# A change to a kernel

A Trainium2 kernel in Tile. Each change is traced through the code before it is run; then its result is given, and at the end why.

## The inputs

From the reference program:

~~~python
D_MODEL = 1024
BATCH = 1
SEQ = 256
DEPTH = 2
N_MIXERS = 4
HEAD_DIM = 64
N_HEADS = D_MODEL // HEAD_DIM
ROPE_THETA = 10000.0
RMS_EPS = 1e-6
NEG_INF = -1e30
ATTN_QBLOCK = 128
MOBA_BLOCK = 256
MOBA_TOPK = 3
MOBA_QCHUNK = 32
MLA_HEADS = N_HEADS
MLA_Q_LORA = 3 * D_MODEL // 8
MLA_KV_LORA = D_MODEL // 4
MLA_NOPE = HEAD_DIM
MLA_ROPE = HEAD_DIM // 2
MLA_V = HEAD_DIM
DIL_GROUPS = ((128, 1), (512, 4), (2048, 16))
DIL_HEADS = N_HEADS
DIL_BLOCK = 128
SB_HEADS = N_HEADS
SB_QBLOCK = 128
D_FF = ((8 * D_MODEL // 3 + 255) // 256) * 256
CONV_WIDTH = 3
CHUNK = 64
N_MIXERS_2 = 2
POOL_WINDOWS = (2, 4, 8, 16)
POOL_GROUPS = len(POOL_WINDOWS)
POOL_GW = D_MODEL // POOL_GROUPS
N_HEADS_2 = 16
HEAD_DIM_2 = D_MODEL // N_HEADS_2
LEFT_CHUNKS = 8
BAND_CHUNKS = LEFT_CHUNKS + 1
BAND = BAND_CHUNKS * CHUNK
REL_CLIP = 256
D_FF_2 = 2816
CONV_W = 3
N_A = (DEPTH + 1) // 2
N_B = DEPTH // 2
EPS = 1e-6
_drawn_inputs = setup_inputs
def setup_inputs(seed=0):
    out = dict(first_inputs(seed))
    for name, value in second_inputs(seed + 1).items():
        if name != "x":
            out[name + "_2"] = value
    return out
def setup_inputs(seed=0):
    import zlib
    import numpy as np
    out = dict(_drawn_inputs(seed))
    spreads = {}
    factors = {'norm_mix': 4.531,
     'b_q_norm': 8.0,
     'b_kv_norm': 8.0,
     'ffn_conv_b': 3.134,
     'mix_norm_2': 3.622,
     'ffn_norm_2': 3.356,
     'pool_b_2': 2.757,
     'attn_q_norm_2': 8.0,
     'attn_k_norm_2': 8.0,
     'attn_rel_bias_2': 5.712,
     'ffn_conv_b_2': 4.837}
    for name, (base, spread) in spreads.items():
        noise = np.random.default_rng([zlib.crc32(name.encode()), seed]).standard_normal(out[name].shape)
        drawn = base * np.exp(spread * noise) if base else spread * noise
        out[name] = jnp.asarray(drawn.astype(out[name].dtype))
    for name, factor in factors.items():
        out[name] = (out[name] * factor).astype(out[name].dtype)
    return out
~~~

## The kernel

This version passes the check below. Parts that the changes do not touch are left out, as marked.

~~~python
from contextlib import ExitStack
import numpy as np
import concourse.bass as bass
import concourse.bacc as bacc
import concourse.tile as tile
from concourse import mybir
from concourse.bass_utils import run_bass_kernel_spmd
F32 = mybir.dt.float32
F32R = mybir.dt.float32r
I32 = mybir.dt.int32
AF = mybir.ActivationFunctionType
OP = mybir.AluOpType
P = 128
S = 256
D = 1024
KD = D // P
DFF = 2816
NH = 16
QL, KVL, KR = 384, 256, 32
POOL_W = (2, 4, 8, 16)
EPS = 1e-6
NEG = -1e30
CH = 2048
SEED = 1597463007.0
def _cols_rope(base, g):
    return [
        base + h * 64 + half * 32 + 16 * quad + i
        for h in range(4 * g, 4 * g + 4) for quad in range(2) for half in range(2) for i in range(16)
    ]
def _mla_slot_head(g, s):
    return 4 * g + (0, 2, 1, 3)[s]
def weight_chunks(t):
    out = []
    def out_proj(w):
        for k in range(0, D, 512):
            for c in range(0, D, 512):
                out.append(w[k : k + 512, c : c + 512])
    def qkv(w, order):
        for g in range(4):
            out.append(w[:, order(0, g)])
            out.append(w[:, order(1024, g)])
            out.append(w[:, 2048 + 256 * g : 2304 + 256 * g])
    def down(w):
        for c in range(0, D, 256):
            for k in range(0, DFF, 1024):
                out.append(w[k : k + 1024, c : c + 256])
    def down_wide(w):
        for c in range(0, D, 512):
            for k in range(0, DFF, 512):
                out.append(w[k : k + 512, c : c + 512])
    def ffn(gate, up, dn, last=False):
        for c in range(0, DFF, 256):
            out.append(gate[:, c : c + 256])
            out.append(up[:, c : c + 256])
        (down_wide if last else down)(dn)
# ... lines 56 to 63 left out
    rope = []
# ... lines 65 to 85 left out
def pack_weights(t):
    pieces = weight_chunks(t)
    w = np.zeros((len(pieces), P, CH), np.float32)
    for c, a in enumerate(pieces):
        kt = a.shape[0] // P
        w[c, :, : kt * a.shape[1]] = a.reshape(kt, P, a.shape[1]).transpose(1, 0, 2).reshape(P, -1)
    return w
G_MIX0, G_MIX1, G_FFN0, G_FFN1, G_FIN, G_MIX20, G_MIX21, G_FFN20, G_FFN21 = (8 * i for i in range(9))
C_CONV = 72
C_QN = C_CONV + 4 * 4 * 22
C_KVN = C_QN + 3
C_PB = C_KVN + 2
C_PS = C_PB + 8
C_GQ = C_PS + 8
C_GK = C_GQ + 1
NPV = C_GK + 1
def pack_params(t):
    v = np.zeros((NPV, P), np.float32)
    def put(c, a):
        a = a.reshape(-1, P)
        v[c : c + a.shape[0]] = a
    for c, a in zip(
        range(0, 72, 8),
        (t["norm_mix"][0], t["norm_mix"][1], t["norm_ffn"][0], t["norm_ffn"][1], t["norm_final"],
         t["mix_norm_2"][0], t["mix_norm_2"][1], t["ffn_norm_2"][0], t["ffn_norm_2"][1]),
    ):
        put(c, a)
    for li in range(4):
        sfx, j = ("", li) if li < 2 else ("_2", li - 2)
        for n in range(3):
            put(C_CONV + (li * 4 + n) * 22, t["ffn_conv_w" + sfx][j][n])
        put(C_CONV + (li * 4 + 3) * 22, t["ffn_conv_b" + sfx][j])
    put(C_QN, t["b_q_norm"][0])
    put(C_KVN, t["b_kv_norm"][0])
    put(C_PB, t["pool_b_2"][0])
    put(C_PS, t["pool_scale_2"][0])
    for c, a in ((C_GQ, t["attn_q_norm_2"][0]), (C_GK, t["attn_k_norm_2"][0])):
        v[c, :64] = a
        v[c, 64:] = a
    return np.ascontiguousarray(v.T)
def pack_bias(t):
    tab = t["attn_rel_bias_2"][0]
    q = np.arange(P)[:, None]
    b = np.zeros((NH, P, 384), np.float32)
    b[:, :, :128] = tab[:, q - np.arange(128)[None, :] + 256]
    b[:, :, 128:] = tab[:, q + 128 - np.arange(256)[None, :] + 256]
    return np.ascontiguousarray(b.reshape(8, 2, P, 384).transpose(0, 2, 1, 3).reshape(8, P, 768))
K_ID, K_MASK, K_C, K_S, K_CM, K_SM = 0, 128, 512, 768, 1024, 1280
NK = 1536
def constants():
    k = np.zeros((P, NK), np.float32)
    k[:, K_ID : K_ID + 128] = np.eye(P, dtype=np.float32)
    q = np.arange(P)[:, None]
    k[:, K_MASK : K_MASK + 128] = np.where(np.arange(128)[None, :] <= q, 0.0, NEG)
    k[:, K_MASK + 128 : K_MASK + 384] = np.where(np.arange(256)[None, :] <= q + 128, 0.0, NEG)
    pos = np.arange(S, dtype=np.float32)
    def tables(dim):
        inv = np.float32(10000.0) ** (-np.arange(0, dim, 2, dtype=np.float32) / np.float32(dim))
        ang = (pos[:, None] * inv[None, :].astype(np.float32)).astype(np.float32)
        return np.cos(ang).T.astype(np.float32), np.sin(ang).T.astype(np.float32)
    sign = np.where(np.arange(P) % 32 < 16, -1.0, 1.0).astype(np.float32)[:, None]
    c, s = tables(64)
    f = 16 * (np.arange(P) // 32 % 2) + np.arange(P) % 16
    k[:, K_C : K_C + S] = c[f]
    k[:, K_S : K_S + S] = s[f] * sign
    c, s = tables(32)
    f = np.arange(P) % 16
    k[:, K_CM : K_CM + S] = c[f]
    k[:, K_SM : K_SM + S] = s[f] * sign
    t = np.zeros((4, S, S), np.float32)
    for i, w in enumerate(POOL_W):
        for tt in range(S):
            n = min(tt + 1, w)
            t[i, tt + 1 - n : tt + 1, tt] = np.float32(1.0) / np.float32(n)
            t[i, tt, tt] -= np.float32(1.0)
    pool = np.zeros((P, 4, 384), np.float32)
    pool[:, :, :256] = t[:, :128].transpose(1, 0, 2)
    pool[:, :, 256:] = t[:, 128:, 128:].transpose(1, 0, 2)
    return k, pool.reshape(P, 1536)
class Prep:
    def __init__(self, net, gain):
        self.net, self.gain = net, gain
        self.u, self.sq = [], []
    def tile(self, k, x):
        n, nc = self.net, self.net.nc
        if k % 2 == 0:
            self.t = n.big("u", F32R)
        t, j = self.t, k % 2
        nc.scalar.activation(t[:, j], x, AF.Copy, scale=self.gain(k))
        nc.vector.scalar_tensor_tensor(t[:, j + 2], x, self.gain(k), t[:, j].bitcast(F32), op0=OP.mult, op1=OP.subtract)
        self.u.append((t[:, j], t[:, j + 2]))
    def square(self, k, x, pool=False):
        n, nc = self.net, self.net.nc
        sq = n.tmp("sq", S, tag="sq", bufs=8)
        if pool and k < 6:
            nc.gpsimd.tensor_tensor(sq, x, x, OP.mult)
        else:
            nc.scalar.activation(sq, x, AF.Square)
        if k == 1:
            acc = n.tmp("acc", S, tag="acc", bufs=2)
            nc.gpsimd.tensor_tensor(acc, self.sq[0], sq, OP.add)
            self.sq = [acc]
        elif 1 < k < 6:
            nc.gpsimd.tensor_tensor(self.sq[0], self.sq[0], sq, OP.add)
        else:
            self.sq.append(sq)
        if k == 7:
            acc, a, b = self.sq
            nc.vector.tensor_tensor(a, a, b, OP.add)
            nc.vector.tensor_tensor(acc, acc, a, OP.add)
            self.sq = [acc]
    def stats(self):
        n, nc = self.net, self.net.nc
        s = n.col_sums([self.sq])
        v = n.col("v")
        nc.vector.tensor_scalar(v[:, :2], s, 1.0 / D, EPS, op0=OP.mult, op1=OP.add)
        self.r = n.rsqrt(v[:, :2], long=True)
    def rows(self):
        self.R = self.net.bcast([self.r[:, 0:1], self.r[:, 1:2]])
class Net:
    def __init__(self, ctx, tc, shapes, xd, wd, pd, bd, kd, td, od):
        self.nc, self.tc, self.shapes = tc.nc, tc, shapes
        self.xd, self.wd, self.pd, self.bd, self.kd, self.td, self.od = xd, wd, pd, bd, kd, td, od
        pool = lambda name, **kw: ctx.enter_context(tc.tile_pool(name=name, **kw))
        self.cp = pool("const", bufs=1)
        self.wp = pool("wp", bufs=3)
        self.ap = pool("act", bufs=18)
        self.tp = pool("tmp", bufs=2)
        self.sp = pool("small", bufs=4)
        self.ps = pool("psum", bufs=1, space=bass.MemoryType.PSUM)
        self.n = self.shared = 0
        self.loaded = self.split = self.used = 0
        self.raw, self.parts, self.heads_l, self.lows = {}, {}, [], []
    def name(self, s):
        self.n += 1
        return f"{s}{self.n}"
    def big(self, s, dt=F32):
        return self.ap.tile([P, 4, S], dt, name=self.name(s), tag="big")
    def tmp(self, s, w=512, tag="tmp", bufs=4, dt=F32):
        return self.tp.tile([P, w], dt, name=self.name(s), tag=tag, bufs=bufs)
    def col(self, s, w=16, long=False):
        return self.sp.tile([P, w], F32, name=self.name(s), tag="lcol" if long else "col", bufs=8 if long else 24)
    def bank(self, tag):
        return self.ps.tile([P, 512], F32, name=self.name(tag), tag=tag, bufs=PSUM_BUFS[tag])
    def gain(self, c):
        return lambda k: self.pv[:, c + k : c + k + 1]
    @staticmethod
    def two(r):
        return r.unsqueeze(1).to_broadcast([r.shape[0], 2, S])
    @staticmethod
    def pair(t):
        return t.rearrange("p (a b) -> p a b", a=2)
    def fetch(self, upto):
        while self.loaded < min(upto, len(self.shapes)):
            c = self.loaded
            kt, cols = self.shapes[c]
            raw = self.wp.tile([P, CH], F32, name=f"raw{c}", tag="raw", bufs=3)
            n = kt * cols
            for a in ([slice(0, n)] if c else [slice(0, n // 2), slice(n // 2, n)]):
                self.nc.sync.dma_start(raw[:, a], self.wd[c, :, a])
            self.raw[c] = raw
            self.loaded += 1
    def want_split(self, c):
        if c >= len(self.shapes) or c < self.split:
            return
        assert c == self.split
        self.split += 1
        nc, n = self.nc, self.shapes[c][0] * self.shapes[c][1]
        raw = self.raw.pop(c)
        h = self.wp.tile([P, CH], F32R, name=f"wh{c}", tag="wh", bufs=3)
        l = self.wp.tile([P, CH], F32R, name=f"wl{c}", tag="wl", bufs=3)
        v = lambda t: t[:, :n].rearrange("p (k c) -> p k c", k=self.shapes[c][0])
        self.parts[c] = (v(h), v(l))
        half = n // 2
        mid = n - 256 * self.shared
        def low_part(eng, a, b):
            if a < b:
                eng.tensor_tensor(l[:, a:b], raw[:, a:b], h[:, a:b].bitcast(F32), OP.subtract)
        for i, a in enumerate((slice(0, half), slice(half, n))):
            def low(i=i):
                if i:
                    low_part(nc.gpsimd, mid, n)
                    low_part(nc.vector, half, mid)
                    self.fetch(c + 4)
                else:
                    low_part(nc.vector, 0, half)
            def high(a=a, low=low):
                nc.scalar.activation(h[:, a], raw[:, a], AF.Copy)
                self.lows.append((c, low))
            self.heads_l.append((c, high))
    def tick(self):
        low = self.lows.pop(0)[1] if self.lows else None
        if self.heads_l:
            self.heads_l.pop(0)[1]()
        if low:
            low()
    def weights(self):
        c = self.used
        self.used += 1
        self.want_split(c)
        while any(x[0] <= c for x in self.heads_l) or any(x[0] <= c for x in self.lows):
            self.tick()
        self.want_split(c + 1)
        self.want_split(c + 2)
        return self.parts.pop(c)
    def mm3(self, out, a, b, start, stop):
        mm = self.nc.tensor.matmul
        mm(out, a[0], b[0], start=start, stop=False)
        mm(out, a[0], b[1], start=False, stop=False)
        mm(out, a[1], b[0], start=False, stop=stop)
    def lin(self, out, w, j, u, k0=0, start=True, stop=True, mid=None):
        kt = w[0].shape[1]
        c = slice(128 * j, min(128 * j + 128, w[0].shape[2]))
        mm = self.nc.tensor.matmul
        for k in range(kt):
            mm(out, w[0][:, k, c], u[k0 + k][0], start=start and k == 0, stop=False)
            mm(out, w[0][:, k, c], u[k0 + k][1], start=False, stop=False)
        if mid:
            mid()
        for k in range(kt):
            mm(out, w[1][:, k, c], u[k0 + k][0], start=False, stop=stop and k == kt - 1)
    def lin2(self, out, w, u, feed=None):
        mm = self.nc.tensor.matmul
        for k in range(8):
            if feed:
                feed(k)
            for j in range(2):
                o, c = out[j], slice(128 * j, 128 * j + 128)
                mm(o, w[0][:, k, c], u[k][0], start=k == 0, stop=False)
                mm(o, w[0][:, k, c], u[k][1], start=False, stop=False)
                mm(o, w[1][:, k, c], u[k][0], start=False, stop=k == 7)
    def lin_tok(self, out, w, cols, u, tt, k0=0, start=True, stop=True, wk=0, kt=None):
        kt = kt or w[0].shape[1]
        for k in range(kt):
            self.mm3(out, [x[:, tt * P : tt * P + P] for x in u[k0 + k]],
                     [x[:, wk + k, cols] for x in w], start and k == 0, stop and k == kt - 1)
    def col_sums(self, groups):
        s = self.bank("pp")
        for n, parts in enumerate(groups):
            for tt in range(2):
                for i, a in enumerate(parts):
                    self.nc.tensor.matmul(s[:, 2 * n + tt : 2 * n + tt + 1], a[:, tt * P : tt * P + P], self.one,
                                          start=i == 0, stop=i == len(parts) - 1)
        return s[:, : 2 * len(groups)]
    def rsqrt(self, v, long=False):
        nc, n = self.nc, v.shape[1]
        y, a = self.col("y", long=long)[:, :n], self.col("a")[:, :n]
        nc.vector.tensor_scalar(y.bitcast(I32), v.bitcast(I32), -0.5, SEED, op0=OP.mult, op1=OP.add)
        for _ in range(3):
            nc.vector.scalar_tensor_tensor(a, y, -0.5, y, op0=OP.mult, op1=OP.mult)
            nc.vector.tensor_tensor(a, a, v, OP.mult)
            nc.vector.scalar_tensor_tensor(y, a, 1.5, y, op0=OP.add, op1=OP.mult)
        return y
    def bcast(self, cols):
        p = self.bank("pp")
        for tt in range(2):
            self.nc.tensor.matmul(p[:, tt * P : tt * P + P], cols[tt].to_broadcast([P, P]), self.ident, start=True, stop=True)
        r = self.tmp("R", S, tag="R", bufs=4)
        self.nc.scalar.activation(r, p[:, :S], AF.Copy)
        return r
    def ffn(self, li, x, pre, act, nxt=None, feed=None):
        nc = self.nc
        cv = lambda n, f: self.pv[:, C_CONV + (li * 4 + n) * 22 + f : C_CONV + (li * 4 + n) * 22 + f + 1]
        u, h, low = pre.u, [], []
        for p in range(11):
            g = self.pad[p % 2]
            t, hh = self.tmp("t"), self.tmp("hh")
            def gated():
                if p:
                    nc.vector.tensor_tensor(g[:, :, 2:], self.pair(pg), self.two(pre.R), OP.mult)
                else:
                    for j in range(2):
                        nc.vector.tensor_tensor(g[:, j, 2:], pg[j], pre.R, OP.mult)
                for j in range(2):
                    nc.scalar.activation(t[:, j * S : j * S + S], g[:, j, 2:], AF.Identity, bias=cv(3, 2 * p + j), scale=cv(2, 2 * p + j))
            w = self.weights()
            if p:
                self.shared = 0
                pg = self.bank("mm")
                self.lin(pg[:, :S], w, 0, u)
# ... lines 366 to 406 left out
        for i in range(4):
            po = [self.bank("mm"), self.bank("sc")]
            for c in range(3):
                w = self.weights()
                for j in range(2):
# ... lines 412 to 415 left out
                    if c == 2:
                        xi = x[i // 2][:, 2 * (i % 2) + j]
                        nc.vector.tensor_tensor(xi, po[j][:, :S], xi, OP.add)
                        nxt.tile(2 * i + j, xi)
                        nxt.square(2 * i + j, xi)
    def turn_back(self, x, i):
        if i == 0:
            self.xt = [self.big("xt").rearrange("p a b -> p (a b)") for _ in range(2)]
        tt, half = i // 2, i % 2
        p = self.bank("pp")
        for k in range(4):
            self.nc.tensor.transpose(p[:, k * P : k * P + P], x[half][:, k, tt * P : tt * P + P], self.ident)
        self.nc.scalar.activation(self.xt[tt][:, half * 512 : half * 512 + 512], p, AF.Copy)
    def down_tok(self, h, low):
        nc = self.nc
        for half in range(2):
# ... lines 432 to 447 left out
        ps = self.bank("sc")
# ... lines 449 to 462 left out
    def divide(self, n):
        nc = self.nc
        s, ls = self.at[n]
        nc.vector.reciprocal(ls[:, 2:4], ls[:, :2])
        for b, c in enumerate(BLOCKS):
            eng = nc.gpsimd if b else nc.vector
            eng.tensor_scalar(s[:, c], s[:, c], ls[:, 2 + b : 3 + b], None, op0=OP.mult)
    def turn(self, n):
        nc = self.nc
        s = self.at[n][0]
        pp = self.bank("pp")
        for b in range(3):
            nc.tensor.transpose(pp[:, b * P : b * P + P], s[:, b * P : b * P + P], self.ident)
        pt = self.tmp("pt", 384, tag="pt", bufs=4)
        if n % 2:
            nc.scalar.activation(pt, pp[:, :384], AF.Copy)
        else:
            nc.vector.tensor_copy(pt, pp[:, :384])
        self.at[n] = pt
    def weigh(self, i):
        nc = self.nc
        pv = self.bank("pv")
# ... lines 485 to 497 left out
    def step(self, n):
        low = None
        if n >= 5 and n % 2:
            low = self.weigh((n - 5) // 2)
        if 3 <= n < NH + 3:
            self.turn(n - 3)
        if n < NH:
            self.scores(n)
        if low:
            low()
        if 1 <= n < NH + 1:
            self.divide(n - 1)
    STEPS = NH + 4
    def new_attention(self, shared):
        self.shared = shared
        self.at, self.o, self.v = {}, [], []
    def values(self, u, r):
        nc = self.nc
        w = self.weights()
        p = self.bank("mm")
        v = self.ap.tile([P, 2, S], F32, name=self.name("v"), tag="v", bufs=4)
        for tt in range(2):
            self.lin_tok(p[:, tt * S : tt * S + S], w, slice(0, 256), u, tt)
            self.tick()
            if tt == 0:
                yield
        for tt in range(2):
            nc.scalar.activation(v[:, tt], p[:, tt * S : tt * S + S], AF.Copy, scale=r[:, tt : tt + 1])
        self.v.append(v)
        yield
# ... lines 528 to 540 left out
    def out_second(self, x, nxt):
        for c in range(2):
# ... lines 543 to 545 left out
            for i in range(2):
                po = self.bank("mm")
                for j in range(2):
                    self.lin(po[:, j * S : j * S + S], w, 2 * i + j, self.o, 4)
                    if c == 0:
                        self.tick()
                xi = x[c][:, 2 * i : 2 * i + 2]
                self.nc.vector.tensor_tensor(xi, self.pair(po), xi, OP.add)
                for f in (nxt.tile, lambda k, a: nxt.square(k, a, True)):
                    for j in range(2):
                        f(4 * c + 2 * i + j, xi[:, j])
    @staticmethod
    def chain(*gens):
        for g in gens:
            yield from g
    def run(self, g, n=100):
        for _ in range(n):
            if next(g, self) is self:
                return
    def grouped(self, proj, x, nxt):
        self.run(proj(0))
        n = 0
        for g in range(1, 4):
            q = proj(g)
            for i in range(4):
                self.run(q, 1)
                self.step(n)
                n += 1
                if i % 2:
                    self.run(q, 1)
            self.run(q)
        q = self.out_first(x)
        while n < self.STEPS:
            self.step(n)
            n += 1
            self.run(q, 1)
        self.run(q)
        self.out_second(x, nxt)
    def rope(self, p, c, s):
        nc = self.nc
        a, b = self.tmp("ra"), self.tmp("rb")
        nc.vector.stream_shuffle(b, p, SWAP)
        nc.vector.tensor_tensor(self.pair(a), self.pair(p), self.two(c), OP.mult)
        nc.gpsimd.tensor_tensor(self.pair(b), self.pair(b), self.two(s), OP.mult)
        return a, b
    def moba(self, x, pre, nxt):
        nc = self.nc
        self.new_attention(2)
        qks = {}
        cr = sr = None
        def proj(g):
            nonlocal cr, sr
            qk = qks[g] = self.big("qk")
            late = []
            def turn(p, n):
                a, b = self.rope(p, cr, sr)
                late.append(lambda: nc.vector.tensor_tensor(qk[:, 2 * n : 2 * n + 2], self.pair(a), self.pair(b), OP.add))
            w = self.weights()
            for n in range(2):
                p = self.bank("mm")
                for j in range(2):
                    self.lin(p[:, j * S : j * S + S], w, j, pre.u, mid=None if g else {(0, 1): pre.stats, (1, 0): pre.rows}.get((n, j)))
                    self.tick()
                    if late:
                        late.pop()()
                    if j == 0:
                        if (g, n) == (0, 1):
                            cr, sr = (self.tmp("rope", S, tag="R", bufs=4) for _ in range(2))
                            nc.gpsimd.tensor_tensor(cr, self.k[:, K_C : K_C + S], pre.R, OP.mult)
                            nc.gpsimd.tensor_tensor(sr, self.k[:, K_S : K_S + S], pre.R, OP.mult)
                            turn(p0, 0)
                        yield
                if n == 0:
                    w = self.weights()
                    p0 = p
                if (g, n) != (0, 0):
                    turn(p, n)
                yield
            vs = self.values(pre.u, pre.r)
            next(vs)
            late.pop()()
            yield
            next(vs)
            yield
        def at_head(n):
            qk, rows = qks[n // 4], slice(64 * (n % 2), 64 * (n % 2) + 64)
            return qk[rows, n // 2 % 2], qk[rows, 2 + n // 2 % 2], self.k[:, K_MASK : K_MASK + 384], 0.125
        self.at_head = at_head
        self.grouped(proj, x, nxt)
    def mla(self, x, pre, nxt):
        nc = self.nc
        self.new_attention(2)
        u = pre.u
        ct = [self.big("c").rearrange("p a b -> p (a b)") for _ in range(2)]
        c = [ct[k // 4][:, k % 4 * S : k % 4 * S + S] for k in range(6)]
        cu, ut, sq = [], [], []
        def split(k):
            if k in (0, 2, 3):
                ut.append(self.big("cu", F32R))
            t, j, g = ut[-1], int(k in (1, 4)), self.gain(C_QN)(k)
            nc.scalar.activation(t[:, j], c[k], AF.Copy, scale=g)
            nc.vector.scalar_tensor_tensor(t[:, j + 2], c[k], g, t[:, j].bitcast(F32), op0=OP.mult, op1=OP.subtract)
            cu.append((t[:, j], t[:, j + 2]))
        for i in range(3):
            w = self.weights()
            if i == 0:
                pc = [self.bank("mm")[:, :S] for _ in range(2)]
                self.lin2(pc, w, u)
                self.tick()
                self.tick()
                pre.stats()
                continue
            p = self.bank("mm")
            for j in range(2):
                n = KR if (i, j) == (2, 1) else P
                self.lin(p[:n, j * S : j * S + S], w, j, u, mid=pre.rows if (i, j) == (1, 1) else None)
                self.tick()
                if (i, j) == (1, 1):
                    for k in (0, 1):
                        nc.vector.tensor_tensor(c[k], pc[k], pre.R, OP.mult)
                        split(k)
            if i == 1:
                nc.vector.tensor_tensor(self.pair(ct[0][:, 512:]), self.pair(p), self.two(pre.R), OP.mult)
            else:
                nc.vector.tensor_tensor(c[4], p[:, :S], pre.R, OP.mult)
                nc.vector.tensor_tensor(c[5][:KR], p[:KR, S:], pre.R[:KR], OP.mult)
# ... lines 672 to 689 left out
        ps = []
# ... lines 691 to 701 left out
        RK = self.bcast([r[:, 2:3], r[:, 3:4]])
# ... lines 703 to 706 left out
        sc = self.col("sc", long=True)
        nc.vector.tensor_scalar(sc[:, :2], r[:, :2], 96.0 ** -0.5, None, op0=OP.mult)
        def turn_queries(a):
            ra, rb = self.rope(ps[a], cm, sm)
            nc.vector.tensor_tensor(ra, ra, rb, OP.add)
            for b in range(4):
                nc.sync.dma_start(q[2 * a + b // 2][64:96, 2 * (b % 2) : 2 * (b % 2) + 2], self.pair(ra)[32 * b : 32 * b + 32])
# ... lines 714 to 716 left out
        def heads_rows(w, t, u, j0):
            p = self.bank("mm")
            for j in range(2):
                self.lin(p[:, j * S : j * S + S], w, j0 + j, u)
                self.tick()
                if j == 0:
                    yield
            for par in range(2):
                nc.scalar.activation(t[:64, 2 * par : 2 * par + 2], self.pair(p)[64 * par : 64 * par + 64], AF.Copy)
            yield
        def nope(a):
            w = self.weights()
            for g in range(2):
                yield from heads_rows(w, q[2 * a + g], cu, 2 * g)
        def vals():
            w = self.weights()
            for g in range(4):
                p = self.bank("mm")
                v = self.ap.tile([P, 2, S], F32, name=self.name("v"), tag="v", bufs=4)
# ... lines 736 to 750 left out
        def at_head(n):
            g, s = n // 4, 2 * (n % 2) + n // 2 % 2
            return q[g][:96, s], k[g][:96, s], self.k[:, K_MASK : K_MASK + 384], sc[:, :2]
        self.at_head = at_head
        fill = self.chain(vals(), nope(1))
        first = self.out_first(x)
# ... lines 757 to 764 left out
    def pool_layer(self, x, pre, nxt):
# ... lines 766 to 771 left out
        self.shared = 4
# ... lines 773 to 795 left out
        def feed(k):
            while todo[0] and todo[0][0] <= k + 3:
                kk = todo[0].pop(0)
                T, f = tm[kk // 4][:, 384 * (kk // 2 % 2) : 384 * (kk // 2 % 2) + 384], kk % 2
                z = zt[kk // 2]
                y = self.bank("pp" if f else "sc")
                nc.tensor.matmul(y[:, :S], z[:, f * P : f * P + P], T[:, :S], start=True, stop=False)
                nc.tensor.matmul(y[:, P:S], z[:, S + f * P : S + f * P + P], T[:, S:384], start=False, stop=True)
                ys[kk] = self.tmp("y", S, tag="R", bufs=4)
                nc.scalar.activation(ys[kk], y[:, :S], AF.Identity, bias=self.bs[:, kk : kk + 1], scale=self.gain(C_PS)(kk))
                if kk == 0:
                    continue
                kk = todo[1].pop(0)
                xk = xn[kk // 4][:, kk % 4]
                nc.vector.tensor_tensor(xk, xk, ys.pop(kk), OP.add)
                nxt.tile(kk, xk)
                nxt.square(kk, xk)
            while not todo[0] and todo[1] and todo[1][0] <= k + 2:
                kk = todo[1].pop(0)
                xk = xn[kk // 4][:, kk % 4]
                nc.vector.tensor_tensor(xk, xk, ys.pop(kk), OP.add)
                nxt.tile(kk, xk)
                nxt.square(kk, xk)
        return xn, feed
    def chunk_attn(self, x, pre, nxt):
# ... lines 821 to 825 left out
        def proj(g):
# ... lines 827 to 832 left out
            for n in range(2):
# ... lines 834 to 849 left out
                for j in range(2):
                    self.lin(p[:, j * S : j * S + S], w, j, u)
                    self.tick()
                    if j == 0:
                        yield
                nc.scalar.activation(qk[:, 2 * n : 2 * n + 2], self.pair(p), AF.Copy)
                nc.scalar.activation(q2, p, AF.Square)
                yield
            vs = self.values(u, pre.r)
            next(vs)
            ss = self.bank("pp")
            for tt in range(2):
                for n in range(2):
                    for j in range(2):
                        c = tt * 8 + n * 4 + j * 2
                        nc.tensor.matmul(ss[:, c : c + 2], sq[n][:, j * S + tt * P : j * S + tt * P + P], self.sel, start=True, stop=True)
            vv = self.col("vv")
            for tt in range(2):
                nc.vector.tensor_scalar(vv[:, tt * 8 : tt * 8 + 8], ss[:, tt * 8 : tt * 8 + 8], rsq[:, tt : tt + 1], 1.0 / 64, op0=OP.mult, op1=OP.mult)
            nc.vector.tensor_scalar(vv, vv, EPS, None, op0=OP.add)
            y = self.rsqrt(vv)
            f = self.col("f")
            for tt in range(2):
                nc.vector.tensor_scalar(f[:, tt * 8 : tt * 8 + 8], y[:, tt * 8 : tt * 8 + 8], pre.r[:, tt : tt + 1], None, op0=OP.mult)
            yield
            next(vs)
            for n in range(2):
                pb = self.bank("pp")
                for j in range(2):
                    for tt in range(2):
                        c = tt * 8 + n * 4 + j * 2
                        for par in range(2):
                            nc.tensor.matmul(pb[64 * par : 64 * par + 64, j * S + tt * P : j * S + tt * P + P],
                                             f[:, c + par : c + par + 1].to_broadcast([P, 64]), self.ident, start=True, stop=True)
                nc.vector.scalar_tensor_tensor(qk[:, 2 * n : 2 * n + 2], qk[:, 2 * n : 2 * n + 2], self.pv[:, C_GQ + n : C_GQ + n + 1], self.pair(pb), op0=OP.mult, op1=OP.mult)
            for hp in (2 * g, 2 * g + 1):
                for a in range(2):
                    nc.gpsimd.memset(bias[hp][:64, a * 384 + 64 : a * 384 + 128], NEG)
                    nc.gpsimd.memset(bias[hp][:64, a * 384 + 320 : a * 384 + 384], NEG)
            yield
        def at_head(n):
            qk, rows = qks[n // 4], slice(64 * (n % 2), 64 * (n % 2) + 64)
            return qk[rows, n // 2 % 2], qk[rows, 2 + n // 2 % 2], bias[n // 2][:, n % 2 * 384 : n % 2 * 384 + 384], 1.0
        self.at_head = at_head
        self.grouped(proj, x, nxt)
    def build(self):
        nc = self.nc
        self.k = self.cp.tile([P, NK], F32, name="consts")
        self.pv = self.cp.tile([P, NPV], F32, name="params")
        xt = [self.big("xin").rearrange("p a b -> p (a b)") for _ in range(2)]
        nc.scalar.dma_start(self.k[:, K_ID : K_ID + P], self.kd[:, K_ID : K_ID + P])
        for half in range(2):
            for tt in range(2):
                c = slice(512 * half, 512 * half + 512)
                nc.sync.dma_start(xt[tt][:, c], self.xd[tt * P : tt * P + P, c])
            if half == 0:
                nc.sync.dma_start(self.pv, self.pd)
        self.fetch(2)
        nc.sync.dma_start(self.k[:, K_MASK:], self.kd[:, K_MASK:])
        self.fetch(3)
        self.ident = self.k[:, K_ID : K_ID + P]
        self.one = self.cp.tile([P, 1], F32, name="one")
        nc.vector.memset(self.one, 1.0)
        self.sel = self.cp.tile([P, 2], F32, name="sel")
        nc.vector.memset(self.sel, 0.0)
        nc.vector.memset(self.sel[:64, 0:1], 1.0)
        nc.vector.memset(self.sel[64:, 1:2], 1.0)
        self.pad = []
        for i in range(2):
            t = self.cp.tile([P, 2, S + 2], F32, name=f"pad{i}")
            nc.gpsimd.memset(t[:, :, 0:2], 0.0)
            self.pad.append(t)
        x = [self.big("x") for _ in range(2)]
        pre = [Prep(self, self.gain(c)) for c in (G_MIX0, G_FFN0, G_MIX1, G_FFN1, None, G_FFN20, G_MIX21, G_FFN21)]
        warm = self.cp.tile([P, S], mybir.dt.bfloat16, name="warm")
        nc.gpsimd.memset(warm, 0.0)
        wps = self.bank("pv")
        for _ in range(WARM):
            nc.tensor.matmul(wps[:, :S], warm[:, :P], warm, start=True, stop=True)
        nc.scalar.activation(self.sel, self.sel, AF.Copy)
        self.shared = 4
        self.want_split(0)
        ps = []
        for k in range(0, 8, 2):
            p = self.bank("mm" if k else "sc")
            for j in range(2):
                for tt in range(2):
                    nc.tensor.transpose(p[:, j * S + tt * P : j * S + tt * P + P], xt[tt][:, (k + j) * P : (k + j) * P + P], self.ident)
            ps.append(p)
        for _ in range(WARM):
            nc.tensor.matmul(wps[:, :S], warm[:, :P], warm, start=True, stop=True)
        for k in range(0, 8, 2):
            xk = x[k // 4][:, k % 4 : k % 4 + 2]
            if k < 4:
                nc.vector.tensor_copy(xk, self.pair(ps[k // 2]))
            else:
                nc.scalar.activation(xk, self.pair(ps[k // 2]), AF.Copy)
            for j in range(2):
                pre[0].tile(k + j, xk[:, j])
            if k in (2, 6):
                self.tick()
        for k in range(8):
            pre[0].square(k, x[k // 4][:, k % 4], k < 4)
        nc.vector.tensor_scalar(self.pv[:, C_GQ : C_GQ + 1], self.pv[:, C_GQ : C_GQ + 1], 0.125, None, op0=OP.mult)
        self.bs = self.cp.tile([P, 8], F32, name="bs")
        nc.vector.tensor_tensor(self.bs, self.pv[:, C_PB : C_PB + 8], self.pv[:, C_PS : C_PS + 8], OP.mult)
        self.gg = self.cp.tile([P, 8], F32, name="gg")
        nc.vector.tensor_tensor(self.gg, self.pv[:, G_FIN : G_FIN + 8], self.pv[:, G_MIX20 : G_MIX20 + 8], OP.mult)
        pre[4] = PoolPrep(self, lambda k: self.gg[:, k : k + 1])
        self.moba(x, pre[0], pre[1])
        self.ffn(0, x, pre[1], AF.Gelu, pre[2])
        self.mla(x, pre[2], pre[3])
        self.ffn(1, x, pre[3], AF.Gelu, pre[4])
        x, feed = self.pool_layer(x, pre[4], pre[5])
        self.ffn(2, x, pre[5], AF.Silu, pre[6], feed)
        self.chunk_attn(x, pre[6], pre[7])
        self.ffn(3, x, pre[7], AF.Silu)
class PoolPrep(Prep):
    def __init__(self, net, gain):
        super().__init__(net, gain)
        self.sums = [[], []]
    def square(self, k, x, pool=False):
        n, nc = self.net, self.net.nc
        for i in range(2):
            sq = n.tmp("sq", S, tag="sq", bufs=8)
            nc.scalar.activation(sq, x, AF.Square, scale=n.gain(G_FIN)(k) if i else 1.0)
            if k == 1:
                acc = n.tmp("acc", S, tag="acc", bufs=2)
                nc.gpsimd.tensor_tensor(acc, self.sums[i][0], sq, OP.add)
                self.sums[i] = [acc]
            elif 1 < k < 6:
                nc.gpsimd.tensor_tensor(self.sums[i][0], self.sums[i][0], sq, OP.add)
            else:
                self.sums[i].append(sq)
    def stats(self):
        n, nc = self.net, self.net.nc
        s = n.col_sums(self.sums)
        v, w = n.col("v"), n.col("w")
        nc.vector.tensor_scalar(v[:, 0:2], s[:, 0:2], 1.0 / D, EPS, op0=OP.mult, op1=OP.add)
        nc.vector.reciprocal(w[:, 0:2], v[:, 0:2])
        nc.vector.scalar_tensor_tensor(v[:, 2:4], s[:, 2:4], 1.0 / D, w[:, 0:2], op0=OP.mult, op1=OP.mult)
        nc.vector.tensor_scalar(v[:, 2:4], v[:, 2:4], EPS, None, op0=OP.add)
        self.r = n.rsqrt(v[:, :4], long=True)
        self.rr = n.col("rr", long=True)
        nc.vector.tensor_tensor(self.rr[:, :2], self.r[:, 0:2], self.r[:, 2:4], OP.mult)
WARM = 20
PSUM_BUFS = {"mm": 3, "sc": 2, "pp": 2, "pv": 1}
BLOCKS = (slice(0, 128), slice(128, 384))
SWAP = [(i + 16) % 32 for i in range(32)]
def kernel(**inputs):
    t = {n: np.asarray(a) for n, a in inputs.items()}
    k, pool = constants()
    arrays = {
        "x": np.ascontiguousarray(t["x"].reshape(S, D)),
        "w": pack_weights(t),
        "params": pack_params(t),
        "bias": pack_bias(t),
        "consts": k,
        "pool": pool,
    }
    shapes = [(a.shape[0] // P, a.shape[1]) for a in weight_chunks(t)]
    nc = bacc.Bacc("TRN2", target_bir_lowering=False, num_devices=1)
    args = [nc.dram_tensor(n, a.shape, F32, kind="ExternalInput").ap() for n, a in arrays.items()]
    out = nc.dram_tensor("out_0_dram", (S, D), F32, kind="ExternalOutput").ap()
    with tile.TileContext(nc) as tc, ExitStack() as ctx:
        net = Net(ctx, tc, shapes, *args, out)
        with tc.manual_schedule():
            net.build()
    r = run_bass_kernel_spmd(nc, [arrays], core_ids=[0])
    return r.results[0]["out_0_dram"].reshape(1, S, D)
~~~

## The check

Each version is built for the chip and then run in the instruction-level simulator with its race detector on. The run must end, and the outputs must be finite and agree with the reference within bounds. A version can fail by a data race, a semaphore race, a deadlock, NaN or inf, wrong values, a read of memory that it has not written, or a refusal by the build. The simulator fills memory that was never written with NaN and refuses most reads of bytes that still belong to an earlier tile. Tile gives a tile its slot at its first write; tiles of one tag take their slots in the order in which the code first writes them, while other ready work may be reordered; a deadlock over slots is found when the kernel is built.

## Change 1, to the kernel above

~~~diff
--- before.py
+++ after.py
@@ -165,15 +165,15 @@
 class Prep:
     def __init__(self, net, gain):
         self.net, self.gain = net, gain
-        self.u, self.sq = [], []
+        self.u, self.sq, self.t = {}, [], {}
     def tile(self, k, x):
         n, nc = self.net, self.net.nc
         if k % 2 == 0:
-            self.t = n.big("u", F32R)
-        t, j = self.t, k % 2
+            self.t[k // 2] = n.big("u", F32R)
+        t, j = self.t[k // 2], k % 2
         nc.scalar.activation(t[:, j], x, AF.Copy, scale=self.gain(k))
         nc.vector.scalar_tensor_tensor(t[:, j + 2], x, self.gain(k), t[:, j].bitcast(F32), op0=OP.mult, op1=OP.subtract)
-        self.u.append((t[:, j], t[:, j + 2]))
+        self.u[k] = (t[:, j], t[:, j + 2])
     def square(self, k, x, pool=False):
         n, nc = self.net, self.net.nc
         sq = n.tmp("sq", S, tag="sq", bufs=8)
@@ -235,16 +235,21 @@
     @staticmethod
     def pair(t):
         return t.rearrange("p (a b) -> p a b", a=2)
-    def fetch(self, upto):
+    def load(self, upto):
         while self.loaded < min(upto, len(self.shapes)):
             c = self.loaded
             kt, cols = self.shapes[c]
             raw = self.wp.tile([P, CH], F32, name=f"raw{c}", tag="raw", bufs=3)
             n = kt * cols
-            for a in ([slice(0, n)] if c else [slice(0, n // 2), slice(n // 2, n)]):
-                self.nc.sync.dma_start(raw[:, a], self.wd[c, :, a])
+            m = n // (4 if c < 2 else 1)
+            for a in range(0, n, m):
+                self.nc.sync.dma_start(raw[:, a : a + m], self.wd[c, :, a : a + m])
+                if c == 0:
+                    yield
             self.raw[c] = raw
             self.loaded += 1
+    def fetch(self, upto):
+        self.run(self.load(upto))
     def want_split(self, c):
         if c >= len(self.shapes) or c < self.split:
             return
@@ -256,20 +261,25 @@
         l = self.wp.tile([P, CH], F32R, name=f"wl{c}", tag="wl", bufs=3)
         v = lambda t: t[:, :n].rearrange("p (k c) -> p k c", k=self.shapes[c][0])
         self.parts[c] = (v(h), v(l))
-        half = n // 2
-        mid = n - 256 * self.shared
+        half, mid = n // 2, n - 256 * self.shared
+        quarters = c < 2
         def low_part(eng, a, b):
             if a < b:
                 eng.tensor_tensor(l[:, a:b], raw[:, a:b], h[:, a:b].bitcast(F32), OP.subtract)
-        for i, a in enumerate((slice(0, half), slice(half, n))):
-            def low(i=i):
-                if i:
+        m = n // 4 if quarters else half
+        for i, a in enumerate(range(0, n, m)):
+            def low(i=i, a=a):
+                if quarters:
+                    low_part(nc.vector if i in (1, 3) else nc.gpsimd, a, a + m)
+                    if i == 3:
+                        self.fetch(c + 4)
+                elif i:
                     low_part(nc.gpsimd, mid, n)
                     low_part(nc.vector, half, mid)
                     self.fetch(c + 4)
                 else:
                     low_part(nc.vector, 0, half)
-            def high(a=a, low=low):
+            def high(a=slice(a, a + m), low=low):
                 nc.scalar.activation(h[:, a], raw[:, a], AF.Copy)
                 self.lows.append((c, low))
             self.heads_l.append((c, high))
@@ -304,16 +314,20 @@
             mid()
         for k in range(kt):
             mm(out, w[1][:, k, c], u[k0 + k][0], start=False, stop=stop and k == kt - 1)
-    def lin2(self, out, w, u, feed=None):
+    def lin2(self, out, w, u, feed=None, late=False):
         mm = self.nc.tensor.matmul
         for k in range(8):
             if feed:
                 feed(k)
             for j in range(2):
-                o, c = out[j], slice(128 * j, 128 * j + 128)
-                mm(o, w[0][:, k, c], u[k][0], start=k == 0, stop=False)
-                mm(o, w[0][:, k, c], u[k][1], start=False, stop=False)
-                mm(o, w[1][:, k, c], u[k][0], start=False, stop=k == 7)
+                c = slice(128 * j, 128 * j + 128)
+                mm(out[j], w[0][:, k, c], u[k][0], start=k == 0, stop=False)
+                mm(out[j], w[0][:, k, c], u[k][1], start=False, stop=False)
+                if not late:
+                    mm(out[j], w[1][:, k, c], u[k][0], start=False, stop=k == 7)
+        for k in range(8 if late else 0):
+            for j in range(2):
+                mm(out[j], w[1][:, k, 128 * j : 128 * j + 128], u[k][0], start=False, stop=k == 7)
     def lin_tok(self, out, w, cols, u, tt, k0=0, start=True, stop=True, wk=0, kt=None):
         kt = kt or w[0].shape[1]
         for k in range(kt):
@@ -593,6 +607,7 @@
         self.new_attention(2)
         qks = {}
         cr = sr = None
+        ph = {}
         def proj(g):
             nonlocal cr, sr
             qk = qks[g] = self.big("qk")
@@ -600,30 +615,43 @@
             def turn(p, n):
                 a, b = self.rope(p, cr, sr)
                 late.append(lambda: nc.vector.tensor_tensor(qk[:, 2 * n : 2 * n + 2], self.pair(a), self.pair(b), OP.add))
-            w = self.weights()
             for n in range(2):
+                w = self.weights()
+                if g == 0:
+                    ph[n] = [self.bank("mm" if n else "sc")[:, :S] for _ in range(2)]
+                    self.lin2(ph[n], w, pre.u, late=n == 0)
+                    if n:
+                        pre.stats()
+                    self.tick()
+                    self.tick()
+                    continue
                 p = self.bank("mm")
                 for j in range(2):
-                    self.lin(p[:, j * S : j * S + S], w, j, pre.u, mid=None if g else {(0, 1): pre.stats, (1, 0): pre.rows}.get((n, j)))
+                    self.lin(p[:, j * S : j * S + S], w, j, pre.u)
                     self.tick()
-                    if late:
-                        late.pop()()
+                    while late:
+                        late.pop(0)()
                     if j == 0:
-                        if (g, n) == (0, 1):
-                            cr, sr = (self.tmp("rope", S, tag="R", bufs=4) for _ in range(2))
-                            nc.gpsimd.tensor_tensor(cr, self.k[:, K_C : K_C + S], pre.R, OP.mult)
-                            nc.gpsimd.tensor_tensor(sr, self.k[:, K_S : K_S + S], pre.R, OP.mult)
-                            turn(p0, 0)
                         yield
-                if n == 0:
-                    w = self.weights()
-                    p0 = p
-                if (g, n) != (0, 0):
-                    turn(p, n)
+                turn(p, n)
                 yield
             vs = self.values(pre.u, pre.r)
             next(vs)
-            late.pop()()
+            if g == 0:
+                pre.rows()
+                cr, sr = (self.tmp("rope", S, tag="R", bufs=4) for _ in range(2))
+                nc.gpsimd.tensor_tensor(cr, self.k[:, K_C : K_C + S], pre.R, OP.mult)
+                nc.gpsimd.tensor_tensor(sr, self.k[:, K_S : K_S + S], pre.R, OP.mult)
+                for n in range(2):
+                    a, b = self.tmp("ra"), self.tmp("rb")
+                    for i in range(2):
+                        c = slice(i * S, i * S + S)
+                        nc.vector.stream_shuffle(b[:, c], ph[n][i], SWAP)
+                        nc.vector.tensor_tensor(a[:, c], ph[n][i], cr, OP.mult)
+                    nc.gpsimd.tensor_tensor(self.pair(b), self.pair(b), self.two(sr), OP.mult)
+                    late.append(lambda a=a, b=b, n=n: nc.vector.tensor_tensor(qk[:, 2 * n : 2 * n + 2], self.pair(a), self.pair(b), OP.add))
+            while late:
+                late.pop(0)()
             yield
             next(vs)
             yield
@@ -896,17 +924,20 @@
         nc = self.nc
         self.k = self.cp.tile([P, NK], F32, name="consts")
         self.pv = self.cp.tile([P, NPV], F32, name="params")
-        xt = [self.big("xin").rearrange("p a b -> p (a b)") for _ in range(2)]
-        nc.scalar.dma_start(self.k[:, K_ID : K_ID + P], self.kd[:, K_ID : K_ID + P])
-        for half in range(2):
-            for tt in range(2):
-                c = slice(512 * half, 512 * half + 512)
-                nc.sync.dma_start(xt[tt][:, c], self.xd[tt * P : tt * P + P, c])
-            if half == 0:
-                nc.sync.dma_start(self.pv, self.pd)
+        x = [self.big("x") for _ in range(2)]
+        nc.scalar.dma_start(self.pv[:, :C_CONV], self.pd[:, :C_CONV])
+        first = self.load(1)
+        for k in range(0, 8, 2):
+            nc.sync.dma_start(x[k // 4][:, k % 4 : k % 4 + 2], self.xd[:, k : k + 2])
+            next(first)
+        self.run(first)
         self.fetch(2)
-        nc.sync.dma_start(self.k[:, K_MASK:], self.kd[:, K_MASK:])
+        nc.sync.dma_start(self.k[:, K_ID : K_ID + P], self.kd[:, K_ID : K_ID + P])
+        nc.sync.dma_start(self.k[:, K_C : K_C + 2 * S], self.kd[:, K_C : K_C + 2 * S])
         self.fetch(3)
+        nc.sync.dma_start(self.pv[:, C_CONV:], self.pd[:, C_CONV:])
+        nc.sync.dma_start(self.k[:, K_MASK : K_C], self.kd[:, K_MASK : K_C])
+        nc.sync.dma_start(self.k[:, K_CM:], self.kd[:, K_CM:])
         self.ident = self.k[:, K_ID : K_ID + P]
         self.one = self.cp.tile([P, 1], F32, name="one")
         nc.vector.memset(self.one, 1.0)
@@ -919,7 +950,6 @@
             t = self.cp.tile([P, 2, S + 2], F32, name=f"pad{i}")
             nc.gpsimd.memset(t[:, :, 0:2], 0.0)
             self.pad.append(t)
-        x = [self.big("x") for _ in range(2)]
         pre = [Prep(self, self.gain(c)) for c in (G_MIX0, G_FFN0, G_MIX1, G_FFN1, None, G_FFN20, G_MIX21, G_FFN21)]
         warm = self.cp.tile([P, S], mybir.dt.bfloat16, name="warm")
         nc.gpsimd.memset(warm, 0.0)
@@ -929,27 +959,20 @@
         nc.scalar.activation(self.sel, self.sel, AF.Copy)
         self.shared = 4
         self.want_split(0)
-        ps = []
+        xs = [x[k // 4][:, k % 4] for k in range(8)]
         for k in range(0, 8, 2):
-            p = self.bank("mm" if k else "sc")
             for j in range(2):
-                for tt in range(2):
-                    nc.tensor.transpose(p[:, j * S + tt * P : j * S + tt * P + P], xt[tt][:, (k + j) * P : (k + j) * P + P], self.ident)
-            ps.append(p)
-        for _ in range(WARM):
-            nc.tensor.matmul(wps[:, :S], warm[:, :P], warm, start=True, stop=True)
+                pre[0].tile(k + j, xs[k + j])
+            self.tick()
+        self.want_split(1)
+        while self.heads_l or self.lows:
+            self.tick()
+        sq = [self.tmp("sq", S, tag="sq", bufs=8) for _ in range(8)]
+        for k in range(8):
+            nc.scalar.activation(sq[k], xs[k], AF.Square)
         for k in range(0, 8, 2):
-            xk = x[k // 4][:, k % 4 : k % 4 + 2]
-            if k < 4:
-                nc.vector.tensor_copy(xk, self.pair(ps[k // 2]))
-            else:
-                nc.scalar.activation(xk, self.pair(ps[k // 2]), AF.Copy)
-            for j in range(2):
-                pre[0].tile(k + j, xk[:, j])
-            if k in (2, 6):
-                self.tick()
-        for k in range(8):
-            pre[0].square(k, x[k // 4][:, k % 4], k < 4)
+            nc.vector.tensor_tensor(sq[k], sq[k], sq[k + 1], OP.add)
+        pre[0].sq = sq[::2]
         nc.vector.tensor_scalar(self.pv[:, C_GQ : C_GQ + 1], self.pv[:, C_GQ : C_GQ + 1], 0.125, None, op0=OP.mult)
         self.bs = self.cp.tile([P, 8], F32, name="bs")
         nc.vector.tensor_tensor(self.bs, self.pv[:, C_PB : C_PB + 8], self.pv[:, C_PS : C_PS + 8], OP.mult)
@@ -992,7 +1015,7 @@
         self.r = n.rsqrt(v[:, :4], long=True)
         self.rr = n.col("rr", long=True)
         nc.vector.tensor_tensor(self.rr[:, :2], self.r[:, 0:2], self.r[:, 2:4], OP.mult)
-WARM = 20
+WARM = 16
 PSUM_BUFS = {"mm": 3, "sc": 2, "pp": 2, "pv": 1}
 BLOCKS = (slice(0, 128), slice(128, 384))
 SWAP = [(i + 16) % 32 for i in range(32)]
@@ -1000,7 +1023,7 @@
     t = {n: np.asarray(a) for n, a in inputs.items()}
     k, pool = constants()
     arrays = {
-        "x": np.ascontiguousarray(t["x"].reshape(S, D)),
+        "x": np.ascontiguousarray(t["x"].reshape(S, KD, P).transpose(2, 1, 0)),
         "w": pack_weights(t),
         "params": pack_params(t),
         "bias": pack_bias(t),
~~~

### Trace

1. The diff in order.
 - `Prep`: `u` and `t` become dicts keyed by `k` and `k // 2`.
 - `fetch` becomes the generator `load` plus a wrapper; chunks 0 and 1 are fetched in quarters (tag "raw", 3 slots).
 - `want_split`: four heads and four lows for chunks 0 and 1 (tags "wh", "wl").
 - `lin2`: a `late` flag moves the `w[1]` products to the end.
 - `moba.proj`: group 0 uses `lin2` into two "sc" and two "mm" banks; `stats`, `rows` and the rope move; `late` becomes a FIFO.
 - `build`: x arrives transposed from DRAM, straight into the `x` tiles; constants and params are loaded in pieces; transposes and copies go; squares are written out into `sq`.
 - `WARM` is 16; the host array "x" is (128, 8, 256).

2. `Prep`. Printed readers index `u[k0 + k]`, `u[k]` or append to their own list `cu`. With `tile(k, x)` called for k = 0..7, key `k` returns what list position k returned. `self.t[k // 2]` is created at even k before odd k reads it. `PoolPrep` calls `super().__init__`. Whether a left-out line slices or iterates `pre.u` cannot be seen.

3. `load`. Chunk 0 comes from `qkv` in the visible shape 1024 x 256: n = 2048, m = 512, `range(0, 2048, 512)` gives 4 DMAs. In `build` the four `next(first)` calls each issue one quarter and stop at the yield. `self.run(first)` resumes, sets `self.raw[0]`, makes `loaded` 1 and ends. `fetch(2)` loads chunk 1 as four DMAs without yields; `fetch(3)` loads chunk 2 with m = n, one DMA. `run` allows 100 steps and stops on exhaustion. All 2048 columns get written.

4. `want_split(0)`: heads at a = 0, 512, 1024, 1536. Are the closures bound late? `low(i=i, a=a)` and `high(a=slice(a, a + m), low=low)` bind by default, and `m` is fixed within one call. Lows go to Pool for i = 0, 2 and Vector for 1, 3, all SBUF operands of the kind Pool already receives in `low_part(nc.gpsimd, mid, n)`. For later chunks `range(0, n, half)` yields two passes for even n, for example n = 1536, half = 768.

5. Ticks in `build`. Trip k=0: head 0. k=2: head 1, low 0. k=4: head 2, low 1. k=6: head 3, low 2. Then `want_split(1)` finds `split` equal to 1 and `raw[1]` present, adding four heads. The `while` loop runs low 3 of chunk 0, whose `self.fetch(4)` puts raw3 in raw0's slot; all eight readers of raw0 have been emitted by then. It ends with low 3 of chunk 1 and `fetch(5)`, after which `loaded` is 5. `heads_l` and `lows` are empty.

6. Could weights run out of "wh" slots? `weights()` for c = 0 queues chunk 2. `lin2` n=0 is emitted, then two ticks: heads 2a, 2b and low 2a. `weights()` for c = 1 pops raw3, which is loaded. After `lin2` n=1 the first tick runs low 2b with `fetch(6)` and head 3a, the first write of wh3 into wh0's slot; every matmul on wh0 is already emitted. In `values`, c = 2 queues chunk 4, and its head 4a is written after both `lin2` calls, so wh1 is finished too. Each slot wait points at earlier code, so no cycle forms.

7. `lin2` with `late=True`: `out[j]` starts at k = 0 in the first loop, and `stop=k == 7` falls in the second loop. Each `out[j]` has its own bank, so one start does not clear the other's bits; the Trainium skill's PSUM page makes `first_mm` clear the whole bank over the written quadrants. The product set is unchanged.

8. PSUM slots in group 0: `ph[0]` takes both "sc", `ph[1]` two of three "mm", `values` the third "mm". "pp" serves `col_sums` and then `bcast`, two slots. The next "mm" is in proj(1) and the next "sc" in `scores`, after the shuffle and multiply have read `ph`. "sc" is no longer taken by the transposes, so `ph[0]` is its first user.

9. Group-0 rope. `pre.stats()` sets `pre.r` at n = 1, before `values(pre.u, pre.r)` evaluates it. `pre.rows()` makes `pre.R` before `cr` and `sr`; that is three of four "R" slots. `ra`, `rb` twice is four "tmp" tiles against bufs=4: all four are written, then the `late` adds release them, with no fifth between. Vector reads one PSUM operand per instruction (`ph[n][i]` with `cr`), which the skill's PSUM page permits; the Pool multiply has only `b` and `sr`, in SBUF. The column layout i*S matches the former `p[:, j * S ...]`. The lambda binds `a`, `b`, `n`.

10. Groups 1 to 3. The yields are two per n and two around `values`, six, as `grouped` consumes (4 + 2). The `late` of n = 0 runs after the j = 0 matmul of n = 1; that of n = 1 runs after `next(vs)`. `qk` is therefore complete before its group's heads are scored. `weights()` now runs at the start of the following resume, still in chunk order q, k, v.

11. Inputs. `reshape(S, KD, P).transpose(2, 1, 0)` gives [p, k, s] = x[s, 128k + p], exactly what the transposes produced. `self.xd[:, k : k + 2]` is [128, 2, 256], and so is the destination. Four DMAs cover both `x` tiles before `pre[0].tile` reads them.

12. Are all constants written? `k`: 0–128, 512–1024, 128–512 and 1024–1536 make 1536 columns. `pv`: 0–72 then 72–NPV. `gain(0)` needs only the first piece; `C_GQ`, `C_PB` and `C_PS` need the second, issued before those Vector instructions, on a queue whose first slot-waiting DMA (raw3) comes later. The identity is first read in `rows`.

13. Squares: eight "sq" tiles in eight slots, first written 0..7 by ScalarE. Vector adds 1 into 0, 3 into 2, 5 into 4, 7 into 6; `sq[::2]` picks those four. `col_sums` sums four parts with start at i = 0 and stop at i = 3. The first column's group closes before the second one's start clears bits, so its data stays. The total equals the former sum.

14. "big" tiles: the two `xin` are gone; x, u and qk stay far below 18 at this point. The removed second warm-up block and the copies produced nothing else that printed code reads: `xt` was local and `self.xt` is made in `turn_back`.

15. Weighing: no fault found. The riskiest new access is the four-tile rope in "tmp" together with `ph` held in "sc" and "mm"; it closes with `while late: late.pop(0)()` after both `ph` reads and before proj(1). The remaining doubt is a left-out line that treats `pre.u` as a list. The forecast is a pass.

Verdict before the run: it passes the check (chance of passing: 89 in 100).

### Result

The version passed the check.

## Why change 1 passed

A near version read memory that it had not written, or went out of bounds:

~~~text
RuntimeError: Attempt to read data for sbuf tensor qk20_224 (id: 38) accessed memory that's uninitialized
~~~

From that version to this one (the hunks that bear on the fault; 12 others are left out):

~~~diff
--- before.py
+++ after.py
@@ -616,19 +628,8 @@
                 p = self.bank("mm")
                 for j in range(2):
-                    self.lin(p[:, j * S : j * S + S], w, j, pre.u, mid=pre.rows if (g, n, j) == (0, 1, 1) else None)
+                    self.lin(p[:, j * S : j * S + S], w, j, pre.u)
                     self.tick()
-                    if late:
-                        late.pop()()
-                    if (g, n, j) == (0, 1, 1):
-                        cr, sr = (self.tmp("rope", S, tag="R", bufs=4) for _ in range(2))
-                        nc.gpsimd.tensor_tensor(cr, self.k[:, K_C : K_C + S], pre.R, OP.mult)
-                        nc.gpsimd.tensor_tensor(sr, self.k[:, K_S : K_S + S], pre.R, OP.mult)
-                        a, b = self.tmp("ra"), self.tmp("rb")
-                        for i in range(2):
-                            c = slice(i * S, i * S + S)
-                            nc.vector.stream_shuffle(b[:, c], ph[i], SWAP)
-                            nc.vector.tensor_tensor(a[:, c], ph[i], cr, OP.mult)
-                        nc.gpsimd.tensor_tensor(self.pair(b), self.pair(b), self.two(sr), OP.mult)
-                        late.append(lambda a=a, b=b: nc.vector.tensor_tensor(qk[:, 0:2], self.pair(a), self.pair(b), OP.add))
+                    while late:
+                        late.pop(0)()
                     if j == 0:
                         yield
@@ -637,5 +638,19 @@
             vs = self.values(pre.u, pre.r)
             next(vs)
-            late.pop()()
+            if g == 0:
+                pre.rows()
+                cr, sr = (self.tmp("rope", S, tag="R", bufs=4) for _ in range(2))
+                nc.gpsimd.tensor_tensor(cr, self.k[:, K_C : K_C + S], pre.R, OP.mult)
+                nc.gpsimd.tensor_tensor(sr, self.k[:, K_S : K_S + S], pre.R, OP.mult)
+                for n in range(2):
+                    a, b = self.tmp("ra"), self.tmp("rb")
+                    for i in range(2):
+                        c = slice(i * S, i * S + S)
+                        nc.vector.stream_shuffle(b[:, c], ph[n][i], SWAP)
+                        nc.vector.tensor_tensor(a[:, c], ph[n][i], cr, OP.mult)
+                    nc.gpsimd.tensor_tensor(self.pair(b), self.pair(b), self.two(sr), OP.mult)
+                    late.append(lambda a=a, b=b, n=n: nc.vector.tensor_tensor(qk[:, 2 * n : 2 * n + 2], self.pair(a), self.pair(b), OP.add))
+            while late:
+                late.pop(0)()
             yield
             next(vs)
~~~

The fragile place is group 0 of `proj`, where both rope additions into `qk` wait in `late`. The new code appends one lambda per n, then `while late: late.pop(0)()` emits both after `next(vs)`, writing `qk[:, 0:2]` and `qk[:, 2:4]` before `scores` reads them through `at_head`.

The near version appended the n=0 lambda at `(g, n, j) == (0, 1, 1)`, below the `if late` pop of that same trip. `turn(p, n)` then appended the n=1 lambda, and the single `late.pop()()` took only that last one. The addition for `qk[:, 0:2]` was never emitted, so the score reads met unwritten bytes. The message names `qk20_224`; that this is group 0's tile follows from the code, since in groups 1 to 3 a pop stood between the two appends.

The rule comes from the code: every deferred write needs its own emission. The message shows the simulator refusing the unwritten read. The kernel before this change also had the single pop, but `turn(p0, 0)` ran at j=0 and the pop at j=1 drained it before `turn(p, 1)`.

On a chip. No chip run of this version is shown, and a pass in the simulator leaves that open.

The trace in hindsight. Steps 9 and 10 decided it: four rope tiles in four "tmp" slots, both lambdas binding `n`, and `qk` complete before its scores. Step 15 names the draining loop as the closing line, which is the line the near version lacked. Recounting gives the same four chunk-0 quarters, six yields in each of groups 1 to 3 and 1536 constant columns. Step 3 took the 1024 x 256 chunk shape partly from left-out lines of `weight_chunks`, and step 2 left open whether an unseen line treats `pre.u` as a list; the pass settles that doubt for these inputs.

To carry over. When a change moves deferred emissions kept in a list, count appends and pops per pass, and check that each deferred write is emitted before its tile is read.
